# A change to a kernel

A Trainium2 kernel in raw Bass. Each change is traced through the code before it is run; then its result is given, and at the end why.

## The inputs

From the reference program:

~~~python
D_MODEL = 1024
BATCH = 1
SEQ = 1024
DEPTH = 1
DEC_BATCH = 1
DEC_SEQ = 512
PAST_LEN = 128
D_FF = 2816
N_HEADS_A = 8
N_KV_A = 2
HEAD_DIM_A = 64
GROUP_A = N_HEADS_A // N_KV_A
WINDOW = 128
BLOCK = 128
N_HEADS_B = 8
Q_LORA = 256
KV_LORA = 128
NOPE_B = 64
ROPE_B = 32
QK_DIM_B = NOPE_B + ROPE_B
V_DIM_B = 64
ROPE_THETA = 10000.0
EPS = 1e-6
A_Q = N_HEADS_A * HEAD_DIM_A
A_KV = N_KV_A * HEAD_DIM_A
IN_WIDTH = A_Q + 2 * A_KV + Q_LORA + KV_LORA + ROPE_B
MIX_WIDTH = N_HEADS_A * HEAD_DIM_A + N_HEADS_B * V_DIM_B
N_MOD = 9
kernel_name = "hymba_swa_mla_macaron_adaln_encoder"
_drawn_inputs = setup_inputs
def setup_inputs(seed: int = 0) -> dict:
    key = jax.random.key(seed)
    ks = jax.random.split(key, 32)
    f32 = jnp.float32
    def nrm(k, shape, std):
        return jax.random.normal(k, shape, f32) * std
    def gain(k, dim):
        return 1.0 + 0.02 * jax.random.normal(k, (DEPTH, dim), f32)
    L = DEPTH
    return {
        "x_prompt": nrm(ks[0], (BATCH, SEQ, D_MODEL), 1.0),
        "x_sample": nrm(ks[1], (DEC_BATCH, DEC_SEQ, D_MODEL), 1.0),
        "c_prompt": nrm(ks[2], (BATCH, D_MODEL), 1.0),
        "c_sample": nrm(ks[3], (DEC_BATCH, D_MODEL), 1.0),
        "ada_w": nrm(ks[4], (L, D_MODEL, N_MOD * D_MODEL), D_MODEL ** -0.5),
        "ada_b": nrm(ks[5], (L, N_MOD * D_MODEL), 0.02),
        "ffn1_norm": gain(ks[6], D_MODEL),
        "ffn1_wg": nrm(ks[7], (L, D_MODEL, D_FF), D_MODEL ** -0.5),
        "ffn1_wu": nrm(ks[8], (L, D_MODEL, D_FF), D_MODEL ** -0.5),
        "ffn1_wd": nrm(ks[9], (L, D_FF, D_MODEL), D_FF ** -0.5),
        "mix_norm": gain(ks[10], D_MODEL),
        "w_in": nrm(ks[11], (L, D_MODEL, IN_WIDTH), D_MODEL ** -0.5),
        "swa_q_norm": gain(ks[12], HEAD_DIM_A),
        "swa_k_norm": gain(ks[13], HEAD_DIM_A),
        "swa_sink": nrm(ks[14], (L, N_HEADS_A), 0.5),
        "mla_q_lora_norm": gain(ks[15], Q_LORA),
        "mla_w_uq": nrm(ks[16], (L, Q_LORA, N_HEADS_B * QK_DIM_B), Q_LORA ** -0.5),
        "mla_kv_lora_norm": gain(ks[17], KV_LORA),
        "mla_w_ukv": nrm(ks[18], (L, KV_LORA, N_HEADS_B * (NOPE_B + V_DIM_B)), KV_LORA ** -0.5),
        "mla_q_norm": gain(ks[19], QK_DIM_B),
        "mla_k_norm": gain(ks[20], QK_DIM_B),
        "w_out": nrm(ks[21], (L, MIX_WIDTH, D_MODEL), MIX_WIDTH ** -0.5),
        "ffn2_norm": gain(ks[22], D_MODEL),
        "ffn2_wg": nrm(ks[23], (L, D_MODEL, D_FF), D_MODEL ** -0.5),
        "ffn2_wu": nrm(ks[24], (L, D_MODEL, D_FF), D_MODEL ** -0.5),
        "ffn2_wd": nrm(ks[25], (L, D_FF, D_MODEL), D_FF ** -0.5),
        "final_norm": gain(ks[26], D_MODEL),
    }
def setup_inputs(seed=0):
    import zlib
    import numpy as np
    out = dict(_drawn_inputs(seed))
    spreads = {}
    factors = {'ffn1_norm': 6.682,
     'mix_norm': 8.0,
     'swa_q_norm': 8.0,
     'swa_k_norm': 8.0,
     'swa_sink': 8.0,
     'mla_q_lora_norm': 8.0,
     'mla_kv_lora_norm': 8.0,
     'mla_q_norm': 8.0,
     'mla_k_norm': 8.0,
     'ffn2_norm': 7.522,
     'final_norm': 2.823}
    for name, (base, spread) in spreads.items():
        noise = np.random.default_rng([zlib.crc32(name.encode()), seed]).standard_normal(out[name].shape)
        drawn = base * np.exp(spread * noise) if base else spread * noise
        out[name] = __import__('jax').numpy.asarray(drawn.astype(out[name].dtype))
    for name, factor in factors.items():
        out[name] = (out[name] * factor).astype(out[name].dtype)
    return out
~~~

## The kernel

This version passes the check below. Parts that the changes do not touch are left out, as marked.

~~~python
from contextlib import ExitStack
import concourse.bass as bass
import numpy as np
from concourse import mybir
F32 = mybir.dt.float32
F32R = mybir.dt.float32r
BF16 = mybir.dt.bfloat16
ALU = mybir.AluOpType
ACT = mybir.ActivationFunctionType
AX_X = mybir.AxisListType.X
P = 128
D = 1024
KD = D // P
S_PROMPT, S_SAMPLE = 1024, 512
TOK = S_PROMPT + S_SAMPLE
CH = 512
NCH = TOK // CH
NT = TOK // P
TPC = CH // P
# ... lines 20 to 57 left out
def build(nc, io):
    with ExitStack() as ctx:
        def sem(name):
            return ctx.enter_context(nc.semaphore(name))
# ... lines 62 to 64 left out
        ident = sb(ctx, "ident", [P, P])
# ... lines 66 to 75 left out
        def placed(offset, items):
            with ExitStack() as e:
                if offset:
                    e.enter_context(nc.sbuf_tensor(f"pad_{items[0][0]}", [P, offset // 4], F32))
                return [e.enter_context(nc.sbuf_tensor(name, shape, dt)) for name, shape, dt in items]
        HW = 2 * KD * TOK * 4
# ... lines 82 to 88 left out
        XR = 4
        x_in = sb(s1, "x_in", [P, XR, D])
# ... lines 91 to 113 left out
        wo_in0, = placed(HW + 36928, [("wo_in0", [P, D], F32)])
        wo_in1, = placed(HW + 45248, [("wo_in1", [P, D], F32)])
        mask3, = placed(HW + 24576, [("mask3", [P, 3, P], F32)])
        mbuf, esink, rden, mask, ident16, sink = placed(HW + 58560, [
# ... lines 118 to 127 left out
            ("kr_t", [P, ROPE], F32), ("kr_r", [P, ROPE], F32)])
        ada_row, = placed(HW + 53248, [("ada_row", [4, 2, CH], F32)])
        gate_row, = placed(HW + 20480, [("gate_row", [2, 2, CH], F32)])
        ada_hi, = placed(HW, [("ada_hi", [P, AH, CH], F32R)])
        ada_w_r, = placed(0, [("ada_w_r", [P, 2, KD, NCH, CH], F32R)])
        c_hl, = placed(HW + 61056, [("c_hl", [P, KD, 4], F32R)])
        fold4, = placed(HW + 61184, [("fold4", [4, 2], F32)])
        rstd_p, rows = placed(HW + 57344, [("rstd_p", [P, 2, NB], F32), ("rows", [P, P], F32)])
        x_junk, diag = placed(HW + 40960, [("x_junk", [P, 2, D], F32), ("diag", [P, 2 * TPC, P], F32)])
        ada_r2, = placed(HW + 57344, [("ada_r2", [P, 2, ADA_W], F32)])
        x_stat, = placed(HW + 60928, [("x_stat", [P, NT, 2], F32)])
        YR = 4
        y_sb, y_sq, fgain = placed(HW + 24576, [("y_sb", [P, YR, D], F32), ("y_sq", [P, 2, D], F32), ("fgain", [P, D], F32)])
        hn, qT_st, ht_hi, kT_st = placed(HW, [
            ("hn", [P, KD, P], F32), ("qT_st", [QKB, 2, HB, P], F32R), ("ht_hi", [P, KD, P], F32R),
            ("kT_st", [QKB, 2, HB, P], F32R)])
        rstd_m, gw_a, gw_b, rope_in, ropeb_in, tab_a, tab_bk, tab_bq, cT_hi, cT_lo = placed(HW + 24576, [
            ("rstd_m", [P, TOK], F32), ("gw_a", [P, 2, 2, DA], F32), ("gw_b", [P, 2, 2, ROPE], F32),
            ("rope_in", [P, 2 * DA + 2 * ROPE], F32), ("ropeb_in", [P, 2 * ROPE], F32),
            ("tab_a", [P, 2, 2, DA], F32), ("tab_bk", [P, 2, ROPE], F32), ("tab_bq", [P, 2, ROPE], F32),
            ("cT_hi", [P, 3, P], F32R), ("cT_lo", [P, 3, P], F32R)])
        z_sb, z_sq, sw_hl, qb_sb, kb_sb = placed(HW + 37888, [
            ("z_sb", [P, W_IN], F32), ("z_sq", [P, 5 * P], F32), ("sw_hl", [P, 2, 5 * P], F32R),
            ("qb_sb", [P, HB, QKB], F32), ("kb_sb", [P, HB, QKB], F32)])
        ht_lo, = placed(HW + 58560, [("ht_lo", [P, KD, P], F32R)])
        m_sq = kb_sb
        vb_hl, vb_out = XT_r[:, :, 0:VHL], XT_r[:, :, 0:VHL].bitcast(F32)
        def spare(k, i, at=XT_r):
            return at[:, k, CH + i * CH:CH + (i + 1) * CH]
        def e_slot(i):
            return spare(4 + i % ER // 2, i % ER % 2, XT)
        def p_hi(i):
            return spare(i % HR // 2, i % 2)
        def p_lo(i):
            return spare(2 + i % HR // 2, i % 2)
        def swa_raw(t0, t1, g, at=XT):
            return at[:, 6 + g, CH + t0 * DA:CH + t1 * DA].rearrange("p (t c) -> p t c", c=DA)
        SL, = placed(0, [("SL", [P, 2 * KD, NWC, NB], F32R)])
        SLf, = placed(0, [("SLf", [P, 2 * KD, NWC, NB], F32)])
        rstd_q = SLf[:, 12:14, NWC - 1, :]
        def ada_ring(i):
            return ada_r2[:, i - 2, :] if i >= 2 else SLf[:, 14 + i, NWC - 1, :]
        X4, = placed(HW + 45056, [("X4", [P, KD, NB], F32R)])
# ... lines 171 to 176 stand in the diff
        down1, = placed(HW + 32768, [("down1", [P, D], F32)])
        A21Q, A22Q, A11Q, A12Q = range(4)
        x_sqo, = placed(HW + 45056, [("x_sqo", [P, 4, NB], F32)])
        rstd_a, = placed(HW + 36864, [("rstd_a", [P, 2, NB], F32)])
        rstd_b, y_st = placed(HW + 57344, [("rstd_b", [P, 2, NB], F32), ("y_st", [P, NT, 2], F32)])
        HOME = {B11: (0, 0), B21: (0, KD), T1: (2, 0), T2: (2, KD), T3: (1, 0), B22: (1, KD)}
        def operand(at, at4, j, lo, kp):
            if j == T4:
                return at4[:, 4 * lo + kp, :]
            col, row = HOME[j]
            return at[:, row + 4 * lo + kp, col, :]
        def operand4(at, at4, j, lo):
            if j == T4:
                return at4[:, 4 * lo:4 * lo + 4, :]
            col, row = HOME[j]
            return at[:, row + 4 * lo:row + 4 * lo + 4, col, :]
        x_sq0, = placed(HW + 57344, [("x_sq0", [P, 2, CH], F32)])
        x_sq1, = placed(HW + 40960, [("x_sq1", [P, KD, CH], F32)])
        x_sq2a, = placed(HW + 4096, [("x_sq2a", [P, KD // 2, CH], F32)])
        x_sq2b, = placed(HW + 16384, [("x_sq2b", [P, KD // 2, CH], F32)])
        fold, ada_part = placed(HW + 62464, [("fold", [P, QB], F32), ("ada_part", [P, ADA_PER, 2, P // QB], F32)])
        scr_sw = nc.dram_tensor("scr_sw", (NT, P, 2, 5 * P), F32, kind="Internal").ap()
        scr_va = nc.dram_tensor("scr_va", (NT, P, KVA * DA), F32, kind="Internal").ap()
        scr_qb = nc.dram_tensor("scr_qb", (2, QKB, HB, TOK), F32, kind="Internal").ap()
        scr_kb = nc.dram_tensor("scr_kb", (2, QKB, HB, TOK), F32, kind="Internal").ap()
        scr_vb = nc.dram_tensor("scr_vb", (NT, P, HB * VHL), F32, kind="Internal").ap()
        scr_xt = nc.dram_tensor("scr_xt", (P, KD, TOK), F32, kind="Internal").ap()
        w_in, w_uq, w_ukv = io["w_in"][0], io["mla_w_uq"][0], io["mla_w_ukv"][0]
        mix_pieces = [(w_in[k * P:(k + 1) * P, :], win_in[:, k, :], win_hi[:, k, :], win_lo[:, k, :]) for k in range(KD)]
        mix_pieces += [(w_uq.rearrange("(k p) c -> p k c", p=P), uq_in[:, :, :], uq_hi[:, :, :], uq_lo[:, :, :]),
                       (w_ukv, ukv_in[:, :], ukv_hi[:, :], ukv_lo[:, :])]
        N_MW = len(mix_pieces)
        Z_COLS = ((0, 512), (512, 768), (768, W_IN))
        row_plan = [(io["ada_b"].rearrange("a (r m) -> (a r) m", m=P), 0, NJ, P),
                    (io["ffn1_norm"].rearrange("a (r m) -> (a r) m", m=P), ROW_G, KD, P),
                    (io["mix_norm"].rearrange("a (r m) -> (a r) m", m=P), ROW_G + KD, KD, P),
                    (io["ffn2_norm"].rearrange("a (r m) -> (a r) m", m=P), ROW_G + 2 * KD, KD, P),
                    (io["mla_q_lora_norm"].rearrange("a (r m) -> (a r) m", m=P), ROW_QL, QL // P, P),
                    (io["mla_kv_lora_norm"], ROW_KVL, 1, P),
                    (io["mla_q_norm"][:, 0:NOPE], ROW_QN, 1, NOPE),
                    (io["mla_k_norm"][:, 0:NOPE], ROW_KN, 1, NOPE),
                    (io["c_prompt"].rearrange("a (r m) -> (a r) m", m=P), ROW_C, KD, P),
                    (io["c_sample"].rearrange("a (r m) -> (a r) m", m=P), ROW_C + KD, KD, P)]
# ... lines 220 to 225 left out
        x_landed = [sem(f"x_landed{i}") for i in range(XR)]
# ... lines 227 to 229 left out
        x_summed, x_inv, diag_ready = sem("x_summed"), sem("x_inv"), sem("diag_ready")
        ada_landed = [sem(f"ada_landed{i}") for i in range(6)]
        ada_hi_done, ada_lo_done = sem("ada_hi_done"), sem("ada_lo_done")
# ... lines 233 to 329 left out
        quart_landed, QUART0, down_landed, DOWN0 = x_landed, 16 * (NT // XR), raw_landed, 0
# ... lines 331 to 408 left out
        def sums_act(act, b, c, span=(0, KD)):
            i, col = b * NCH + c, (slice(c * NB, (c + 1) * NB) if b == 2 else slice(c * CH, (c + 1) * CH))
            for j in range(*span):
# ... lines 412 to 420 left out
                act.activation(sq_slot(i, j), XT[:, k, col], ACT.Square).then_inc(sq_ready, 1)
        def pair_up(eng, b, c, half=None):
            i = b * NCH + c
            for p in range(NPP) if half is None else range(2 * half, 2 * half + 2):
                eng.wait_ge(sq_ready, i * KD + 2 * p + 2)
                eng.tensor_tensor(sq_slot(i, 2 * p), sq_slot(i, 2 * p), sq_slot(i, 2 * p + 1), ALU.add).then_inc(sq_paired, 1)
        def root_act(act, b, c):
            i = b * NCH + c
            act.wait_ge(sq_used, i * NPP + (NPP + 2))
            if b == 1 and c == 0:
                act.wait_ge(unit_ready, unit_at(2 * NR - 1, 5))
            act.activation(rstd_of(i), sum_bank(b, c), ACT.Sqrt, bias=eps_col[:, 0:1],
                           scale=1.0 / D).then_inc(root_ready, 1)
        def sums_pe(pe, b, c, half=None):
            i = b * NCH + c
            pe.wait_ge(root_ready, i + 1)
            if b == 1 and c == 0:
                pe.wait_ge(st_acc, acc_at(2 * NR - 1, KD + 1 - 2 * KD))
            if b == 1 and c == 1:
                pe.wait_ge(st_acc, acc_at(2 * NR - 1, KD + 1))
            for p in range(NPP) if half is None else half if isinstance(half, tuple) else range(2 * half, 2 * half + 2):
                if b == 1:
                    pe.wait_ge(sq_ready, i * KD + 2 * p + 2)
                    pe.matmul(sum_bank(b, c), ones[:, :], sq_slot(i, 2 * p), start=(p == 0), stop=False)
                    pe.matmul(sum_bank(b, c), ones[:, :], sq_slot(i, 2 * p + 1), start=False,
                              stop=(p == NPP - 1)).then_inc(sq_used, 1)
                    continue
                pe.wait_ge(sq_paired, i * NPP + p + 1)
                pe.matmul(sum_bank(b, c), ones[:, :], sq_slot(i, 2 * p), start=(p == 0),
                          stop=(p == NPP - 1)).then_inc(sq_used, 1)
        def root_dve(dve, b, c, half=None):
            i = b * NCH + c
            dve.wait_ge(root_ready, i + 2)
            r = rstd_of(i) if half is None else rstd_of(i)[:, half * (CH // 2):(half + 1) * (CH // 2)]
            mm = dve.reciprocal(r, r)
            if half != 0:
                mm.then_inc(rstd_ready, 1)
        ada_src = io["ada_w"][0].rearrange("(k p) n -> p k n", p=P)
        def ada_home(b):
            return (b % 2, b // 2) if b < 4 else (b - 4, 2)
        def ada_block_load(sp, b):
            half, c = ada_home(b)
            sp.dma_start(ada_w_sb[:, half, :, c, :], ada_src[:, :, b * CH:(b + 1) * CH]).then_inc(ada_landed[b], 16)
        def start_loads(sp):
            sp.wait_ge(consts_set, 1)
# ... lines 466 to 479 stand in the diff
                pe.wait_ge(x_landed[t % XR], (t // XR + 1) * 16)
                pe.wait_ge(x_kept_v, t + 1)
# ... lines 482 to 488 stand in the diff
            if q == 2:
                pe.wait_ge(rstd_ready, 2)
            for t in range(3 * q, 3 * q + 3):
                pe.wait_ge(diag_ready, t + 1)
                j = t % 3
                pe.matmul(PS[:, SPREAD_BANK[q], j * P:(j + 1) * P], ones[:, :], diag[:, t % (2 * TPC), :], start=True, stop=True) \
                  .then_inc(sq_used, 1)
        def ada_bank(b):
            return (7, 4)[b % 2]
        def used_by(b):
            return 4 * (b + 1) if b < 4 else b + 13
        def ada_slot(b, k):
            return (b * KD + k) % AH
        def ada_block(pe, b):
            half, c = ada_home(b)
            if b == 0:
                pe.wait_ge(par_ready, 3)
            if b >= 2:
                pe.wait_ge(ada_kept, b - 1)
            if b >= 4:
                pe.wait_ge(ada_landed[b], 16)
                for k in range(KD):
                    mm = pe.matmul(PS[0:2, ada_bank(b), :], silu_c[:, k, :], ada_w_sb[:, half, k, c, :],
                                   start=(k == 0), stop=(k == KD - 1))
                mm.then_inc(ada_used, 1)
                return
            for k in range(KD):
                if k % 2 == 0:
                    pe.wait_ge(ada_lo_done, b * 4 + k // 2 + 1)
                if k > 0:
                    pe.matmul(PS[0:2, ada_bank(b), :], c_hl[:, k, 0:2], ada_w_r[:, half, k, c, :], start=False, stop=False,
                              skip_group_check=True)
                mm = pe.matmul(PS[0:4, ada_bank(b), :], c_hl[:, k, :], ada_hi[:, ada_slot(b, k), :], start=(k == 0),
                               stop=(k == KD - 1), skip_group_check=True)
                if k == 0:
                    pe.matmul(PS[0:2, ada_bank(b), :], c_hl[:, k, 0:2], ada_w_r[:, half, k, c, :], start=False, stop=False,
                              skip_group_check=True)
                if k % 2 == 1:
                    mm.then_inc(ada_used, 1)
        def ada_turn(pe, b):
            pe.wait_ge(ada_kept, b + 1)
            if b == 0:
                pe.wait_ge(rstd_ready, 2)
            for j in range(CH // P):
                o = (b * (CH // P) + j) * 2
                if b < 4:
                    mm = pe.matmul(PS[:, 5, o:o + 2], ada_row[0:4, b % 2, j * P:(j + 1) * P], fold4[:, :], start=True, stop=True)
                else:
                    mm = pe.transpose(PS[:, ADA_BANK, ADA_COL + o:ADA_COL + o + 2], gate_row[0:2, b % 2, j * P:(j + 1) * P], ident[0:2, 0:2])
            mm.then_inc(ada_turned, 1)
        def start_pe(pe):
            pe.sem_inc(x_turned, 2)
            pe.sem_inc(sq_used, 2)
            pe.sem_inc(ffn_steps, SN)
            pe.wait_ge(rows_landed, 16 * len(row_plan))
            pe.wait_ge(consts_landed, 16)
            pe.transpose(PS[:, 4, 0:NROW], rows[0:NROW, :], ident[0:NROW, 0:NROW]).then_inc(par_psum, 1)
            x_turn(pe, 0)
# ... lines 547 to 553 stand in the diff
            ada_turn(pe, 0)
            for b in range(2, 6):
                ada_block(pe, b)
                if b < 4:
# ... lines 558 to 563 stand in the diff
            ada_turn(pe, 5)
        def x_sums(act, c):
            for t in range(c * TPC, (c + 1) * TPC):
# ... lines 567 to 573 stand in the diff
                               PS[:, 2 * (t % 2) + 1, :].rearrange("p (k m) -> p k m", k=4), ACT.Copy) \
                   .then_inc(x_kept_s, 1)
            act.wait_ge(x_summed, (c + 1) * TPC)
            act.activation(x_stat[:, c * TPC:(c + 1) * TPC, 1], x_stat[:, c * TPC:(c + 1) * TPC, 0], ACT.Sqrt,
                           bias=eps_col[:, 0:1], scale=1.0 / D).then_inc(root_ready, 1)
        def spread_act(act, q):
            act.wait_ge(sq_used, 2 + 3 * (q + 1))
            out = rstd_p[:, q, :] if q < 2 else rstd_q[:, q - 2, :]
            mm = act.activation(out, PS[:, SPREAD_BANK[q], 0:NB], ACT.Copy)
            if q != 2:
                mm.then_inc(rstd_ready, 1)
        def ada_keep(act, b):
            act.wait_ge(ada_used, used_by(b))
            if b >= 2:
                act.wait_ge(ada_turned, b - 1)
            n = 4 if b < 4 else 2
            if b >= 4:
                act.wait_ge(ada_used, used_by(3))
            act.activation((ada_row if b < 4 else gate_row)[0:n, b % 2, :], PS[0:n, ada_bank(b), :], ACT.Copy).then_inc(ada_kept, 1)
        def ada_split_hi(act, b, p):
            half, c = ada_home(b)
            if p == 0:
                act.wait_ge(ada_landed[b], 16)
            if 4 * b + p >= AH // 2:
                act.wait_ge(ada_used, 4 * b + p + 1 - AH // 2)
            s = ada_slot(b, 2 * p)
            act.activation(ada_hi[:, s:s + 2, :], ada_w_sb[:, half, 2 * p:2 * p + 2, c, :], ACT.Copy).then_inc(ada_hi_done, 1)
        def ada_split_lo(dve, b, p):
            half, c = ada_home(b)
            dve.wait_ge(ada_hi_done, 4 * b + p + 1)
            s = ada_slot(b, 2 * p)
            dve.tensor_tensor(ada_w_r[:, half, 2 * p:2 * p + 2, c, :], ada_w_sb[:, half, 2 * p:2 * p + 2, c, :],
                              ada_hi[:, s:s + 2, :].bitcast(F32), ALU.subtract).then_inc(ada_lo_done, 1)
        def start_act(act):
            act.sem_inc(x_kept_s, 2)
            act.sem_inc(root_ready, 1)
            act.wait_ge(par_psum, 1)
            act.activation(silu_c[:, :, :].rearrange("p k s -> p s k"),
                           PS[:, 4, ROW_C:ROW_C + 2 * KD].rearrange("p (s k) -> p s k", s=2), ACT.Silu) \
               .then_inc(silu_ready, 1)
            act.wait_ge(silu_ready, 1)
            act.activation(c_hl[:, :, 0:2], silu_c[:, :, :], ACT.Copy).then_inc(silu_ready, 1)
            act.sem_inc(sq_ready, NCH * KD)
            x_sums(act, 0)
# ... lines 618 to 624 stand in the diff
                if b > 0:
                    ada_keep(act, b - 1)
# ... lines 627 to 636 stand in the diff
            op_shift_act(act, 0, B22)
            ada_keep(act, 5)
            op_hi_act(act, 0, B21)
            spread_act(act, 2)
            spread_act(act, 3)
            st_hi_act(act, 0, 0, 1)
            op_hi_act(act, 0, T1)
            st_hi_act(act, 0, 0, 2)
            op_hi_act(act, 0, T2)
            op_hi_act(act, 0, T3)
        def x_keep_dve(dve, c):
            for t in range(c * TPC, (c + 1) * TPC):
                dve.wait_ge(x_turned, t + 3)
                dve.tensor_copy(XT[:, 0:4, t * P:(t + 1) * P],
                                PS[:, 2 * (t % 2), :].rearrange("p (k m) -> p k m", k=4)).then_inc(x_kept_v, 1)
        def spread_dve(dve, c):
            dve.wait_ge(root_ready, c + 2)
            inv = x_stat[:, c * TPC:(c + 1) * TPC, 1]
            dve.reciprocal(inv, inv).then_inc(x_inv, 1)
            dve.wait_ge(x_inv, c + 1)
            for t in range(c * TPC, (c + 1) * TPC):
                if t >= 2 * TPC:
                    dve.wait_ge(sq_used, 2 + t - 2 * TPC + 1)
                dve.tensor_scalar(diag[:, t % (2 * TPC), :], ident[:, :], x_stat[:, t, 1:2], None, ALU.mult).then_inc(diag_ready, 1)
        def start_dve(dve):
            dve.sem_inc(x_kept_v, 2)
            dve.sem_inc(ada_chain, ADA_N - 1)
            dve.sem_inc(ada_mod_kept, 1)
            dve.memset(ones[:, :], 1.0)
            for i, n in enumerate((1, DA, QKB)):
                dve.memset(eps_col[:, i:i + 1], EPS * n)
            dve.memset(rows[:, :], 1.0).then_inc(consts_set, 1)
            dve.wait_ge(silu_ready, 1)
            dve.tensor_copy(par[:, :], PS[:, 4, 0:NROW]).then_inc(par_ready, 1)
            dve.tensor_tensor(fold4[:, :], ident[0:4, 0:2], ident[0:4, 2:4], ALU.add).then_inc(par_ready, 1)
            dve.wait_ge(silu_ready, 2)
            dve.tensor_tensor(c_hl[:, :, 2:4], silu_c[:, :, :], c_hl[:, :, 0:2].bitcast(F32), ALU.subtract).then_inc(par_ready, 1)
            x_keep_dve(dve, 0)
# ... lines 675 to 682 stand in the diff
            dve.wait_ge(par_ready, 1)
            dve.wait_ge(ada_turned, 4)
            out = PS[:, 5, 0:2 * ADA_FIRST].rearrange("p (j s) -> p j s", s=2)
            for c in range(NCH):
                mm = dve.tensor_tensor(mod[:, 0:2 * KD, c], out[:, 0:2 * KD, int(c * CH >= S_PROMPT)], par[:, 0:2 * KD], ALU.add)
            mm.then_inc(mod_copied, 1)
            dve.wait_ge(mod_copied, 1)
            for c in range(NCH):
                mm = dve.scalar_tensor_tensor(out=hscale[:, 0, :, c], in0=mod[:, SC1 * KD:(SC1 + 1) * KD, c], scalar=1.0,
                                              in1=par[:, ROW_G:ROW_G + KD], op0=ALU.add, op1=ALU.mult)
# ... lines 693 to 703 stand in the diff
            op_lo_dve(dve, 0, T1)
            op_t_dve(dve, 0, T3)
            op_lo_dve(dve, 0, T2)
            op_lo_dve(dve, 0, T3)
        def first_gates(dve):
            dve.wait_ge(ada_turned, 6)
            out = PS[:, ADA_BANK, ADA_COL:ADA_COL + 2 * ADA_FIRST].rearrange("p (j s) -> p j s", s=2)
            for c in range(NCH):
                mm = dve.tensor_tensor(mod[:, 2 * KD:3 * KD, c], out[:, 2 * KD:3 * KD, int(c * CH >= S_PROMPT)],
                                       par[:, 2 * KD:3 * KD], ALU.add)
            mm.then_inc(mod_copied, 1)
            dve.wait_ge(mod_copied, 2)
            mm = dve.tensor_scalar(hgate[:, 0, :, :], mod[:, G1 * KD:(G1 + 1) * KD, :], 0.5, None, ALU.mult)
            mm.then_inc(gate_ready, 1)
            dve.wait_ge(gate_ready, 1)
            dve.tensor_reduce(fold[:, :], ident[:, :].rearrange("p (j c) -> p c j", c=QB), AX_X, ALU.add).then_inc(ada_chain, 1)
        def mix_weight_loads(sp, pieces):
            if pieces[0] == 0:
                sp.wait_ge(part_added, (2 * NR - 1) * 5 + 5)
                sp.wait_ge(st_steps, st_at(2 * NR - 1, 2 * PN))
            else:
                sp.wait_ge(st_steps, st_at(2 * NR - 1, SN))
            for i in pieces:
                src, raw_ = mix_pieces[i][0:2]
                sp.dma_start(raw_, src).then_inc(mw_landed[i // 2], 16)
        def mix_weight_hi(act, pieces):
            for i in pieces:
                act.wait_ge(mw_landed[i // 2], 32)
                act.activation(mix_pieces[i][2], mix_pieces[i][1], ACT.Copy).then_inc(mw_hi_ready, 1)
        def mix_weight_lo(eng, pieces, done=None):
            for i in pieces:
                raw_, hi, lo = mix_pieces[i][1:4]
                eng.wait_ge(mw_hi_ready, i + 1)
                eng.tensor_tensor(lo, raw_, hi.bitcast(F32), ALU.subtract).then_inc(mw_ready if done is None else done, 1)
        def tok(u):
            return bass.ds(u * P, P)
        def chunk_of(u):
            return bass.ds(u // TPC, 1)
        Z_PARTS = ((0, 3), (3, 6), (6, KD))
        def pe_z(pe, u, part):
            if part == 0:
                pe.wait_ge(gN.sem, gN.at(u, "h_lo"))
                pe.wait_ge(aZ.sem, aZ.at(u - 1, "z_copied"))
# ... lines 747 to 756 left out
        def pe_latent(pe, u):
            pe.wait_ge(vZ.sem, vZ.at(u, "ckv"))
            pe.wait_ge(vL.sem, vL.at(u - 1, "cT_lo"))
            for j in range(3):
                c0 = 768 + j * P
                mm = pe.transpose(PS[:, 3, j * P:(j + 1) * P], z_sb[:, c0:c0 + P], ident[:, :])
            mm.then_inc(*pL.tick("latent_T"))
        def pe_t_q(pe, u):
            pe.wait_ge(vM.sem, vM.at(u, "k_rope"))
            pe.wait_ge(aM.sem, aM.at(u, "k_root"))
            for h in range(HB):
                mm = pe.transpose(PS[0:QKB, turn_banks(u)[0] + h // 4, (h % 4) * P:(h % 4 + 1) * P], qb_sb[:, h, :], ident[:, :])
            mm.then_inc(*pT_.tick("qT"))
        def pe_t_k(pe, u):
            for h in range(HB):
                mm = pe.transpose(PS[0:QKB, turn_banks(u)[1] + h // 4, (h % 4) * P:(h % 4 + 1) * P], kb_sb[:, h, :], ident[:, :])
# ... lines 773 to 776 left out
        def pe_s(pe, u):
            pe.wait_ge(vZ.sem, vZ.at(u, "qk"))
            pe.wait_ge(vT.sem, vT.at(u - 1, "q_lo"))
            for j in range(5):
                mm = pe.transpose(PS[:, 4 + j // 4, (j % 4) * P:(j % 4 + 1) * P], z_sq[:, j * P:(j + 1) * P],
                                  ident[:, :])
# ... lines 783 to 821 left out
        def act_z2(act, u):
            act.wait_ge(aZ.sem, aZ.at(u, "z_copied"))
            act.wait_ge(pS.sem, pS.at(u - 1, "swT"))
            act.activation(z_sq[:, 0:256], z_sb[:, 768:1024], ACT.Square, accum_out=st[:, 10:11])
            act.activation(z_sq[:, 256:384], z_sb[:, 1024:1152], ACT.Square, accum_out=st[:, 11:12])
            act.activation(z_sq[:, 384:416], z_sb[:, 1152:1184], ACT.Square, accum_out=krs[:, bass.ds(u, 1)]) \
# ... lines 828 to 832 left out
        def act_z_squares(act, u):
            act.wait_ge(aZ.sem, aZ.at(u, "c_squares"))
            act.activation(z_sq[:, 0:640], z_sb[:, 0:640], ACT.Square).then_inc(*aZ.tick("squares"))
# ... lines 836 to 847 left out
        def act_m(act, u):
# ... lines 849 to 854 left out
            act.activation(s2_, PS[:, qb:qb + 2, 0:384], ACT.Square).then_inc(*aM.tick("q_copied"))
# ... lines 856 to 860 left out
        def act_m_roots(act, u):
            kv = PS[:, up_banks(u)[1]:up_banks(u)[1] + 2, :].rearrange("p b (h c) -> p (b h) c", c=NOPE + VB)
            act.wait_ge(vM.sem, vM.at(u, "q_sum"))
            act.activation(m_sq[:, :, 0:NOPE], kv[:, :, 0:NOPE], ACT.Square).then_inc(*aM.tick("k_square"))
# ... lines 865 to 976 left out
        def dve_t(dve, u, only=None):
# ... lines 978 to 986 left out
        def pool_x(pool, u):
            static = isinstance(u, int)
            pool.wait_ge(rstd_ready, NCH + u // TPC + 1 if static else 2 * NCH)
# ... lines 990 to 1055 left out
        def sp_keep(sp, u):
            if isinstance(u, int) and u < 2:
                sp.wait_ge(xt_kept, 16 * (u + 1))
                keep(sp, TPC * (u + 1), TPC * (u + 2))
# ... lines 1060 to 1180 left out
        for seq, (first, n) in enumerate(seqs):
            for head in range(HB):
                for part in range(n // TPC):
                    units.append(Unit(len(units), "mla", first + part * TPC, list(range(n)), head=head, part=part, seq=seq))
# ... lines 1185 to 1242 left out
        def pe_max_turn(pe, un):
# ... lines 1244 to 1250 left out
            for i in range(4):
                mm = pe.transpose(PS[0:r, 6, i * P:(i + 1) * P], mbuf[:, un.m_slot, b + i:b + i + r], ident[:, :])
# ... lines 1253 to 1294 left out
        def pe_back(pe, un):
# ... lines 1296 to 1298 left out
            for q in range(4):
                mm = pe.transpose(PS[:, 5, q * VW:(q + 1) * VW], acc[0:VW, un.rd, q * P:(q + 1) * P], ident[0:VW, 0:VW])
# ... lines 1301 to 1305 left out
        def pe_turn(pe, un):
            if un.u in turn_no:
# ... lines 1308 to 1311 left out
                for i in range(2 if un.swa else 4):
                    mm = pe.transpose(PS[:, 7, i * P:(i + 1) * P], o_sb[:, c0 + i * P:c0 + (i + 1) * P], ident[:, :])
# ... lines 1314 to 1370 left out
        def o_place(h, un):
# ... lines 1372 to 1374 left out
            return h[:, 4 + un.head // 2, un.tile0 * P:(un.tile0 + TPC) * P], PS[:, 7, :]
# ... lines 1376 to 1482 left out
        def attention_pool(pool):
# ... lines 1484 to 1493 left out
            pool.tensor_copy(ident16[:, :], ident[:, :]).then_inc(ones_rows, 1)
# ... lines 1495 to 1551 left out
        def attention_loads(sp):
# ... lines 1553 to 1569 left out
            def load_v(seq, pair):
                first, n = seqs[seq]
                job = seq * (HB // 2) + pair
                if job >= 2:
                    before = (seq, pair - 2) if pair >= 2 else (0, pair + 2)
                    sp.wait_ge(pv_done, last_step[unit_of(before[0], 2 * before[1] + 1, seqs[before[0]][1] // TPC - 1).u] + 1)
# ... lines 1576 to 1729 left out
        def y_turn(pe, t):
# ... lines 1731 to 1733 left out
            for k in range(KD):
                mm = pe.transpose(PS[:, y_bank(t) + k // 4, (k % 4) * P:(k % 4 + 1) * P], XT[:, k, t * P:(t + 1) * P],
                                  ident[:, :])
# ... lines 1737 to 1739 left out
        def last_act(act):
            for t in range(NT):
# ... lines 1742 to 1744 left out
                act.activation(y_sq[:, t % 2, :], y_psum(t), ACT.Square, accum_out=y_st[:, t, 0:1]).then_inc(y_summed, 1)
                act.wait_ge(y_summed, t + 1)
                act.activation(y_st[:, t, 1:2], y_st[:, t, 0:1], ACT.Sqrt, bias=eps_col[:, 0:1], scale=1.0 / D) \
# ... lines 1748 to 1836 left out
            return R * SN + (n + STEP0)
        def unit_at(R, n):
            return R * UN + (n + UNIT0)
        def hidden_at(R, n, at0):
            return R * 4 + (n + at0)
        def acc_at(R, n):
            return R * (2 * KD) + (n + ACC0)
        def product_step(j, role):
            return 2 * j + role + 1
        def st_slot(u, f):
            return (u + 2 * f) % WS
        UNIT_FROM = (A11Q, A12Q, None, A11Q, A21Q, A22Q, A12Q)
        def unit_src(u):
            if u >= PN:
                return (down0, down1)[u - PN][:, :]
            q = UNIT_FROM[u]
            return (qsum[:, :, :] if q is None else quart[:, q, :, :]).rearrange("p g c -> p (g c)")
        def st_rounds(eng, f, body):
            for h in (2 * f, 2 * f + 1):
                body(h * NR, h)
                loop = (h * NR + 1, (h + 1) * NR - (1 if f else 2))
                with eng.Fori(*loop) as R:
                    body(R, h, f == 0)
                for R in range(loop[1], (h + 1) * NR):
                    body(R, h)
        def enters(R):
            return is_round(R, 0) or is_round(R, 2 * NR)
        def ends(R):
            return is_round(R, 2 * NR - 1) or is_round(R, 4 * NR - 1)
        def turning(R):
            return is_round(R, NR - 1) or is_round(R, 3 * NR - 1)
        def turned(R):
            return is_round(R, NR) or is_round(R, 3 * NR)
        def is_round(R, n):
            return isinstance(R, int) and R == n
        def quart_load(sp, f, q, R, shift, after=None):
            m, kb = {A11Q: (0, 0), A12Q: (0, 1), A21Q: (1, 0), A22Q: (1, 1)}[q]
            src = [io[f"ffn{f + 1}_{name}"][0].rearrange("(k p) f -> p k f", p=P)[
                :, 4 * kb:4 * kb + 4, bass.ds((R * 2 + (m + 2 * shift)) * P, P)] for name in ("wg", "wu")]
            if after is not None:
                sp.wait_ge(unit_ready, unit_at(R, after))
            for g in range(2):
                sp.dma_start(quart[:, q, g, :].rearrange("p (k c) -> p k c", k=4), src[g]).then_inc(quart_landed[q], 16)
        def st_loads(sp, f):
# ... lines 1881 to 1892 stand in the diff
                sp.wait_ge(wo_ready, NWC * KD)
            quart_load(sp, f, A21Q, R0, -R0)
            quart_load(sp, f, A22Q, R0, -R0)
            def body(R, h, ada=False):
                for k in range(KD) if ada else ():
                    ada_load(sp, R, h, k)
                for t in range(2):
                    src = io[f"ffn{f + 1}_wd"][0][bass.ds((R * 2 + (t - 2 * h * NR)) * P, P), :]
                    sp.wait_ge(unit_ready, unit_at(R, 4 + t if enters(R) else 3 + t))
                    sp.dma_start((down0, down1)[t][:, :], src).then_inc(down_landed[t], 16)
                if ends(R):
                    return
                shift = 1 - (h + turning(R)) * NR
                for q, n in ((A21Q, 6), (A22Q, None), (A11Q, UN), (A12Q, None)):
                    quart_load(sp, f, q, R, shift, n)
            st_rounds(sp, f, body)
        def st_hi_act(act, f, R, u, nxt=0):
            if u in (0, 1, 5):
                act.wait_ge(quart_landed[UNIT_FROM[u]], R * 32 + (32 * nxt + 32 + QUART0))
            elif u < PN:
                act.wait_ge(sum_ready, R * 4 + (4 * nxt + {2: 1, 3: 3, 4: 2, 6: 4}[u]))
            else:
                act.wait_ge(down_landed[u - PN], R * 16 + (16 + DOWN0))
            if is_round(R, 0) and u < 3 and not nxt:
                act.wait_ge(ada_used, used_by(3))
            elif is_round(R, 2 * NR) and u < 3 and not nxt:
                act.wait_ge(wo_done, NWC * KD - WS + u + 1)
            elif u < 3:
                act.wait_ge(st_steps, st_at(R, SN * nxt - SN + (2 * PN if u == 0 else SN)))
            else:
                act.wait_ge(st_steps, st_at(R, 2 * (u - 3) + 2))
            act.activation(W_hi[:, st_slot(u, f), :], unit_src(u), ACT.Copy).then_inc(unit_hi, 1)
        def st_lo_pool(pool, f, R, u, nxt=0):
            pool.wait_ge(unit_hi, R * UN + (UN * nxt + u + 1 + UHI0))
            if is_round(R, 0) and u == 2 and not nxt:
                pool.wait_ge(ada_turned, 6)
            pool.tensor_tensor(W_lo[:, st_slot(u, f), :], unit_src(u), W_hi[:, st_slot(u, f), :].bitcast(F32), ALU.subtract) \
                .then_inc(unit_ready, 1)
        def flat(t):
            return t.rearrange("p g c -> p (g c)")
        def st_sum(pool, R, no, nxt=0):
            out, a, b, op = ((qsum[:, :, :], quart[:, A21Q], quart[:, A22Q], ALU.add),
                             (quart[:, A21Q], quart[:, A11Q], quart[:, A21Q], ALU.subtract),
                             (quart[:, A11Q], qsum[:, :, :], quart[:, A11Q], ALU.subtract),
# ... lines 1937 to 2016 left out
        def st_act(act, f):
            def body(R, h, ada=False):
# ... lines 2019 to 2021 left out
                if not enters(R):
                    st_hi_act(act, f, R, 1)
                    st_hi_act(act, f, R, 2)
# ... lines 2025 to 2031 left out
                st_hi_act(act, f, R, 3)
# ... lines 2033 to 2037 left out
                st_hi_act(act, f, R, 4)
# ... lines 2039 to 2044 left out
                st_hi_act(act, f, R, 5)
# ... lines 2046 to 2051 left out
                st_hi_act(act, f, R, 6)
# ... lines 2053 to 2062 left out
                st_hi_act(act, f, R, 7)
# ... lines 2064 to 2068 left out
                if late:
                    st_hi_act(act, f, R, 8)
# ... lines 2071 to 2074 left out
                elif not late:
                    st_hi_act(act, f, R, 8)
                st_hid_act(act, R, 2)
                if turning(R):
                    st_hi_act(act, f, R, 8)
# ... lines 2080 to 2090 left out
                if not ends(R):
                    st_hi_act(act, f, R, 0, 1)
# ... lines 2093 to 2109 left out
            st_hi_act(act, 1, 2 * NR, 0)
            st_hi_act(act, 1, 2 * NR, 1)
# ... lines 2112 to 2114 left out
            st_hi_act(act, 1, 2 * NR, 2)
# ... lines 2116 to 2352 left out
def shape_constants():
    out = {"ident": np.eye(P, dtype=np.float32)}
# ... lines 2355 to 2366 left out
def kernel(**inputs):
# ... lines 2368 to 2378 left out
    for name, s in (("y_prompt", S_PROMPT), ("y_sample", S_SAMPLE)):
        io[name] = nc.dram_tensor(f"out_{name}", (1, s, D), F32, kind="ExternalOutput").ap()
# ... lines 2381 to 2383 left out
~~~

## The check

Each version is built for the chip and then run in the instruction-level simulator with its race detector on. The run must end, and the outputs must be finite and agree with the reference within bounds. A version can fail by a data race, a semaphore race, a deadlock, NaN or inf, wrong values, a read of memory that it has not written, or a refusal by the build. The simulator fills memory that was never written with NaN and refuses most reads of bytes that still belong to an earlier tile.

## Change 1, to the kernel above

~~~diff
--- before.py
+++ after.py
@@ -171,6 +171,9 @@
         X4f, = placed(HW + 45056, [("X4f", [P, KD, NB], F32)])
         hid2, = placed(0, [("hid2", [P, 2 * KD, NWC, NB], F32R)])
         hid2_g, = placed(0, [("hid2_g", [P, 2 * KD, NWC, NB], F32)])
+        x_in2, = placed(HW + 24576, [("x_in2", [P, XR, D], F32)])
+        def x_tile(t):
+            return (x_in if t < 2 * TPC else x_in2)[:, t % XR, :]
         quart, = placed(HW + 24576, [("quart", [P, 4, 2, CH], F32)])
         qsum, = placed(HW + 40960, [("qsum", [P, 2, CH], F32)])
         down0, = placed(HW + 40960, [("down0", [P, D], F32)])
@@ -466,14 +469,17 @@
             for src, r0, nr, w in row_plan:
                 sp.dma_start(rows[r0:r0 + nr, 0:w], src).then_inc(rows_landed, 16)
             sp.dma_start(ident[:, :], io["ident"]).then_inc(consts_landed, 16)
-            for t in range(NT):
+            x_loads(sp, range(2 * TPC))
+            for b in range(4):
+                ada_block_load(sp, b)
+            x_loads(sp, range(2 * TPC, NT))
+        def x_loads(sp, tiles):
+            for t in tiles:
                 x, r = (io["x_prompt"], t * P) if t < S_PROMPT // P else (io["x_sample"], t * P - S_PROMPT)
                 if t >= XR:
                     sp.wait_ge(x_turned, 2 + t - XR + 1)
                     sp.wait_ge(x_summed, t - XR + 1)
-                sp.dma_start(x_in[:, t % XR, :], x[0, r:r + P, :]).then_inc(x_landed[t % XR], 16)
-            for b in range(4):
-                ada_block_load(sp, b)
+                sp.dma_start(x_tile(t), x[0, r:r + P, :]).then_inc(x_landed[t % XR], 16)
         def x_turn(pe, c):
             for t in range(c * TPC, (c + 1) * TPC):
                 i = t % 2
@@ -482,7 +488,7 @@
                 pe.wait_ge(x_kept_s, t + 1)
                 for k in range(KD):
                     mm = pe.transpose(PS[:, 2 * i + k // 4, (k % 4) * P:(k % 4 + 1) * P],
-                                      x_in[:, t % XR, k * P:(k + 1) * P], ident[:, :])
+                                      x_tile(t)[:, k * P:(k + 1) * P], ident[:, :])
                 mm.then_inc(x_turned, 1)
         SPREAD_BANK = (6, 5, 6, 3)
         def spread_pe(pe, q):
@@ -547,7 +553,6 @@
             x_turn(pe, 1)
             spread_pe(pe, 0)
             spread_pe(pe, 1)
-            x_turn(pe, 2)
             pe.wait_ge(silu_ready, 2)
             ada_block(pe, 0)
             ada_block(pe, 1)
@@ -558,6 +563,7 @@
                     ada_turn(pe, b - 1)
                 if b == 3:
                     ada_turn(pe, b)
+                    x_turn(pe, 2)
             spread_pe(pe, 2)
             spread_pe(pe, 3)
             ada_turn(pe, 4)
@@ -567,7 +573,7 @@
                 act.wait_ge(x_landed[t % XR], (t // XR + 1) * 16)
                 if t >= 2:
                     act.wait_ge(x_summed, t - 1)
-                act.activation(x_junk[:, t % 2, :], x_in[:, t % XR, :], ACT.Square, accum_out=x_stat[:, t, 0:1]) \
+                act.activation(x_junk[:, t % 2, :], x_tile(t), ACT.Square, accum_out=x_stat[:, t, 0:1]) \
                    .then_inc(x_summed, 1)
                 act.wait_ge(x_turned, t + 3)
                 act.activation(XT[:, 4:8, t * P:(t + 1) * P],
@@ -618,7 +624,6 @@
             x_sums(act, 1)
             spread_act(act, 0)
             spread_act(act, 1)
-            x_sums(act, 2)
             for b in range(4):
                 ada_split_hi(act, b, 0)
                 ada_split_hi(act, b, 1)
@@ -627,10 +632,11 @@
                 ada_split_hi(act, b, 2)
                 ada_split_hi(act, b, 3)
             ada_keep(act, 3)
-            st_hi_act(act, 0, 0, 0)
+            x_sums(act, 2)
             act.wait_ge(mod_ready, 1)
             op_shift_act(act, 0, B11)
             op_shift_act(act, 0, B12)
+            st_hi_act(act, 0, 0, 0)
             op_hi_act(act, 0, B11)
             op_shift_act(act, 0, B21)
             ada_keep(act, 4)
@@ -675,8 +681,6 @@
             spread_dve(dve, 0)
             x_keep_dve(dve, 1)
             spread_dve(dve, 1)
-            x_keep_dve(dve, 2)
-            spread_dve(dve, 2)
             for b in range(4):
                 for p in range(KD // 2):
                     ada_split_lo(dve, b, p)
@@ -693,11 +697,13 @@
             mm.then_inc(mod_ready, 1)
             dve.wait_ge(mod_ready, 1)
             op_x_dve(dve, 0, B11)
+            x_keep_dve(dve, 2)
             op_x_dve(dve, 0, B12)
             op_x_dve(dve, 0, B21)
             op_x_dve(dve, 0, B22)
             op_t_dve(dve, 0, T1)
             op_lo_dve(dve, 0, B11)
+            spread_dve(dve, 2)
             op_t_dve(dve, 0, T2)
             op_t_dve(dve, 0, T4)
             op_lo_dve(dve, 0, B21)
@@ -1881,12 +1887,11 @@
             R0 = 2 * f * NR
             if f == 0:
                 ada_block_load(sp, 4)
+                ada_block_load(sp, 5)
                 sp.wait_ge(x_turned, NT + 2)
                 sp.wait_ge(x_summed, NT)
             quart_load(sp, f, A11Q, R0, -R0)
-            if f == 0:
-                ada_block_load(sp, 5)
-            else:
+            if f == 1:
                 sp.wait_ge(op_x, OPX0 + 2 * XN + RAW_NO[2][B22])
             quart_load(sp, f, A12Q, R0, -R0)
             if f == 1:
~~~

### Trace

1. Hunks in order.
 - Adds `x_in2` at HW+24576, `[P, XR, D]` F32, and `x_tile(t)`: `x_in` for t<8, `x_in2` for t=8..11.
 - `start_loads`: x tiles 0..7, then ada blocks 0..3, then tiles 8..11, same waits.
 - `x_turn` and `x_sums` read `x_tile(t)`.
 - PE: `x_turn(pe, 2)` moves from before `ada_block(0)` to after `ada_turn(3)`; banks 0..3.
 - ACT: `x_sums(act, 2)` moves after `ada_keep(act, 3)`; `st_hi_act(act, 0, 0, 0)` moves after two `op_shift_act` calls.
 - DVE: `x_keep_dve(2)` moves after `op_x_dve(B11)`; `spread_dve(2)` after `op_lo_dve(B11)`.
 - SP: block 5 loads before the `x_turned`/`x_summed` waits.

2. Space and neighbours of `x_in2`. Bytes are 4*1024*4 = 16384, so HW+24576 to HW+40960, exactly `quart`. `gate_row` ends at 20480+4096 = 24576 and `x_junk` begins at 40960. `x_stat`, `rows`, `rstd_p`, `ada_row` and `diag` lie higher. Does `ada_hi` reach in? It starts at HW with AH slots of 2048 bytes, and AH is not printed. In the passing code the A11Q load goes to HW+24576 after only `x_turned` and `x_summed`, counts that were complete before `ada_split_hi` began. Those waits do not order it after the reads of `ada_hi`, so a longer `ada_hi` would already have raced. AH of 12 fits exactly.

3. Does a quarter load overwrite a live `x_in2` tile? `sp.wait_ge(x_turned, NT + 2)` is 14 = 2 + 12 tiles, and `sp.wait_ge(x_summed, NT)` is 12. PE transposes and ACT squares are the only readers, and both counts sit on the reading instructions. Both stand before the first `quart_load`. The overlap is closed.

4. Who writes `x_in2` before its first read? Tile 8 loads after `x_turned` 7 and `x_summed` 5, and increments `x_landed[0]` to 48. Both readers wait `(8 // 4 + 1) * 16` = 48. Tile 11 waits `x_turned` 10 and `x_summed` 8, which `x_turn(1)` and `x_sums(1)` supply. On each `x_landed[i]` the previous load is fully consumed before the next starts, so two DMAs never fill one count. The quarter loads reuse these semaphores from 48 (`QUART0`), after step 3's waits.

5. Does `ada_hi` now overwrite a live `x_in` tile? The address of `x_in` is left out; suppose it shares HW. ACT's last `x_sums(1)` trip waits `x_turned` 7+3 = 10, all eight transposes, and then `x_summed` 8. Later tiles use `x_in2`, so nothing loads into `x_in` afterwards.

6. Deadlock on PE. In the `b == 3` trip `x_turn(2)` follows `ada_turn(3)`. Tile 8 needs `x_kept_v` and `x_kept_s` at 9: 2 initial plus 8 is 10. Tile 9 needs 10, also present. Tile 10 needs 11, so DVE must keep tile 8. DVE gets there after `op_x_dve(B11)`, whose printed predecessor is `dve.wait_ge(ada_turned, 4)`. `ada_turn(3)` is earlier on PE and supplies it. ACT reaches tile 8 after `ada_keep(3)`, which needs `ada_used` 16 and `ada_turned` 2; both precede `x_turn(2)`. No cycle appears on the printed waits.

7. Can `op_x_dve(B11)` wait on something later? Its body is left out. `HOME[B11]` is (0, 0), columns 0..383 of rows 0..7 of `SL`, inside blocks 0 and 1 of the ada weights' c=0. Those blocks are finished when `ada_turned` is 4. It has no visible need of blocks 4 and 5, which PE runs after `x_turn(2)`. ACT's `op_shift_act(B11)` follows `x_sums(2)`, so tile copies do not need the shift.

8. Later DVE order. `op_t_dve(T1)` and `op_lo_dve(B11)` precede `spread_dve(2)`. T1's home, column 2 of rows 0..7, covers 768..1151 and touches block 4 (1024 on). `ada_block(4)` and `ada_block(5)` are before `spread_pe(2)` on PE and need only `ada_kept` 3 and 4, from `ada_keep(2)` and `ada_keep(3)`. A wait for those blocks can be met. `spread_dve(2)` waits `root_ready` 4: 1 initial plus three Sqrts, the last at the end of `x_sums(2)`. Any T1 wait on `ada_turned` 6 would close a cycle, but no printed line shows one.

9. ACT order. The moved `st_hi_act` waits `quart_landed[A11Q]`, whose load needs `x_turned` 14 and `x_summed` 12. ACT has finished `x_sums(2)` by then. With the old order, putting `x_sums` after it would have been circular; the new order is not. `ada_keep(4)` needs `ada_used` 17 and `ada_turned` 3; `ada_keep(5)` needs 18 and 4. All come without `spread_act(2)` and `spread_act(3)`.

10. PSUM. Could `x_turn(2)` collide in banks 0..3? `ada_bank` is 7 or 4, early turns use 5, and spreads 0 and 1 use 6 and 5. `spread_pe(3)` writes bank 3, which ACT reads for tiles 9 and 11. It waits `diag_ready` 12, after `root_ready` 4, whose Sqrt follows the tile 11 copy on ACT's queue; the Trainium skill's page on PSUM calls ScalarE and VectorE queues strict FIFO. DVE's copies precede its diag writes likewise. Bank 6 is reused only after `rstd_ready` 2.

11. Does the earlier block 5 load hit live bytes? It fills c=2 of rows 8..15. `rstd_q` (rows 12, 13, columns 1152..1535) lies in it, but `spread_act(2)` follows `ada_keep(5)`, which waits 18, hence after the matmuls. T2's home touches it too, later on DVE. `ada_landed[5]` is its own semaphore.

12. `x_junk` and `diag` now live beside the `op_x` work. T4's `X4` covers HW+45056..57344, over half of `x_junk`, `diag` and `ada_row`. `op_t_dve(T4)` still follows `spread_dve(2)` on DVE, so `x_junk` writes are finished through `root_ready` 4. The wait ordering it after PE's diag reads is left out, and PE and `diag` counts are unchanged. `diag` slot 0 for t=8 waits `sq_used` 3, then up to 6; the first spreads reach 8. XT tiles 8..11 are columns 1024 on, while the two `NB` columns of the first operands span tokens below 768, read from the operand sizes.

13. Forecast. No printed line yields a race or cycle. The riskiest access is `x_in2` sharing bytes with `quart`, closed by the kept `x_turned` 14 and `x_summed` 12 waits. Residual risk is in unseen bodies of `op_x_dve` and `op_t_dve`: a raw block overlapping `x_junk`, or a wait on late ada work. A pass is expected.

Verdict before the run: it passes the check (chance of passing: 77 in 100).

### Result

The version passed the check. It also gave the right result on a Trainium2 chip.

## Why change 1 passed

A near version failed with a data race:

~~~text
RaceCondition: Single-core race (core 0)
WRITE(ada_hi) without proper synchronization with prior op WRITE(x_in) that updates x_landed0 to 48, but this WRITE only waited on x_landed0 >= 32. The prior op is SDMA packets on HWDGE queue of SP (qSPDynamicHW) engines 0,1,2,3,4,5,6,7,8,9,10,11,12,13,14,15 (#23 on engine 0).
Prior Instruction I-91 :  SP DMACopy wait:S[x_summed]>=5 out=[dt.float32@x_in_set:[[4096, 128], [1, 1024]]] in=[dt.float32@in_x_sample_set:[[1024, 128], [1, 1024]]] queue=qSPDynamicHW mode=Copy oob_is_err=True cce_op=AluOpType.bypass single_packet=False ant_dge_precooked=True  update:S[x_landed0]+=16
[cut]
~~~

From that version to this one (the hunks that bear on the fault; 2 others are left out):

~~~diff
--- before.py
+++ after.py
@@ -172,4 +172,7 @@
         hid2, = placed(0, [("hid2", [P, 2 * KD, NWC, NB], F32R)])
         hid2_g, = placed(0, [("hid2_g", [P, 2 * KD, NWC, NB], F32)])
+        x_in2, = placed(HW + 24576, [("x_in2", [P, XR, D], F32)])
+        def x_tile(t):
+            return (x_in if t < 2 * TPC else x_in2)[:, t % XR, :]
         quart, = placed(HW + 24576, [("quart", [P, 4, 2, CH], F32)])
         qsum, = placed(HW + 40960, [("qsum", [P, 2, CH], F32)])
@@ -477,5 +480,5 @@
                     sp.wait_ge(x_turned, 2 + t - XR + 1)
                     sp.wait_ge(x_summed, t - XR + 1)
-                sp.dma_start(x_in[:, t % XR, :], x[0, r:r + P, :]).then_inc(x_landed[t % XR], 16)
+                sp.dma_start(x_tile(t), x[0, r:r + P, :]).then_inc(x_landed[t % XR], 16)
         def x_turn(pe, c):
             for t in range(c * TPC, (c + 1) * TPC):
@@ -486,5 +489,5 @@
                 for k in range(KD):
                     mm = pe.transpose(PS[:, 2 * i + k // 4, (k % 4) * P:(k % 4 + 1) * P],
-                                      x_in[:, t % XR, k * P:(k + 1) * P], ident[:, :])
+                                      x_tile(t)[:, k * P:(k + 1) * P], ident[:, :])
                 mm.then_inc(x_turned, 1)
         SPREAD_BANK = (6, 5, 6, 3)
@@ -571,5 +574,5 @@
                 if t >= 2:
                     act.wait_ge(x_summed, t - 1)
-                act.activation(x_junk[:, t % 2, :], x_in[:, t % XR, :], ACT.Square, accum_out=x_stat[:, t, 0:1]) \
+                act.activation(x_junk[:, t % 2, :], x_tile(t), ACT.Square, accum_out=x_stat[:, t, 0:1]) \
                    .then_inc(x_summed, 1)
                 act.wait_ge(x_turned, t + 3)
~~~

The easiest place to break was the late load of tiles 8 to 11. ACT now runs `ada_split_hi` for blocks 0 to 3 before `x_sums(act, 2)`, so its writes of `ada_hi` come before ACT waits for those loads.

The near version still sent tile 8 to `x_in[:, t % XR, :]`. The message names that DMA, waiting `S[x_summed]>=5` and bringing `x_landed0` to 48, against a write of `ada_hi` that had waited only for 32. So `x_in` and `ada_hi` share bytes, though the address of `x_in` is left out. Before the change, `x_sums(act, 2)` preceded the splits, so ACT had already waited for 48.

`return (x_in if t < 2 * TPC else x_in2)[:, t % XR, :]` keeps this version right. Tiles 0 to 7 are loaded, squared and turned before ACT leaves `x_sums(act, 1)`; tiles 8 to 11 go to HW+24576 up to HW+40960. The load, transpose and square all use `x_tile(t)`.

Those bytes are `quart`'s. `sp.wait_ge(x_turned, NT + 2)` and `sp.wait_ge(x_summed, NT)`, 14 and 12, hold the first `quart_load` until all twelve tiles are consumed. The message shows that this write lacked a wait covering the earlier DMA's full count; that only the full count means the data has landed is on the Trainium skill's DMA page.

The trace in hindsight. The forecast was right. Step 5 decided it, with step 3 for the new bytes; step 5 supposed the overlap, and the message confirms it.

Step 2, "A11Q load goes to HW+24576": A11Q is index 2, so HW+32768; A21Q is at HW+24576 and came after the same waits.

Step 7, "inside blocks 0 and 1": `ada_home` puts rows 0 to 7 at c=0 in block 0 only.

Step 8, "need only `ada_kept` 3 and 4": both blocks also wait `ada_landed[b]` at 16.

Step 10, "It waits `diag_ready` 12": its first bank 3 write waits 10, still after `root_ready` 4.

Steps 7, 8 and 12 leaned on unprinted bodies, step 2 on the unprinted AH; the run found no fault there.

To carry over. When late DMA loads are moved past work that writes a buffer sharing their bytes, compare the semaphore count that the writer has waited for with the count of the last load into those bytes. If the late tiles get another home, check that every load and read uses it and that the next owner of the new bytes waits for all readers.
